# A change to a kernel

A Trainium2 kernel in Tile. Each change is traced through the code before it is run; then its result is given, and at the end why.

## The inputs

From the reference program:

~~~python
D_MODEL = 1024
BATCH = 1
SEQ = 2048
DEPTH = 1
GLA_HEADS = 4
GLA_DK = 32
GLA_DV = 64
GLA_RANK = 16
GLA_TAU = 16.0
GLA_CHUNK = 64
SWA_HEADS = 8
SWA_KV_HEADS = 2
SWA_HD = 64
WINDOW = 128
BLOCK = 128
N_BUCKETS = 32
MAX_DISTANCE = 128
CONV_CH = 256
CONV_WIDTH = 31
D_FF = 2816
FFN_CONV_WIDTH = 3
EPS = 1e-6
GLA_QK = GLA_HEADS * GLA_DK
GLA_V = GLA_HEADS * GLA_DV
SWA_Q = SWA_HEADS * SWA_HD
SWA_KV = SWA_KV_HEADS * SWA_HD
D_MIX = GLA_V + SWA_Q + CONV_CH
IN_SPLITS = (GLA_QK, GLA_QK, GLA_V, GLA_RANK, GLA_V, SWA_Q, SWA_KV, SWA_KV, CONV_CH, CONV_CH)
D_IN = GLA_QK + GLA_QK + GLA_V + GLA_RANK + GLA_V + SWA_Q + SWA_KV + SWA_KV + CONV_CH + CONV_CH
kernel_name = "hymba_gla_swa_conformer_convffn"
_first_inputs = setup_inputs
_narrow_inputs = setup_inputs
~~~

The reference program's inputs, by name, type and shape:

~~~text
x: float32 [1, 2048, 1024]
attn_norm_g: float32 [1, 1024]
w_in: float32 [1, 1024, 2064]
gla_w_a2: float32 [1, 16, 128]
gla_b_a: float32 [1, 128]
gla_out_g: float32 [1, 256]
swa_q_g: float32 [1, 64]
swa_k_g: float32 [1, 64]
swa_sinks: float32 [1, 8]
rel_bias: float32 [32, 8]
conv_dw_w: float32 [1, 31, 256]
conv_dw_b: float32 [1, 256]
conv_ln_g: float32 [1, 256]
conv_ln_b: float32 [1, 256]
branch_scale: float32 [1, 1024]
w_out: float32 [1, 1024, 1024]
ffn_norm_g: float32 [1, 1024]
w_up: float32 [1, 1024, 5632]
ffn_conv_w: float32 [1, 3, 5632]
ffn_conv_b: float32 [1, 5632]
w_down: float32 [1, 2816, 1024]
~~~

## The kernel

This version passes the check below. Parts that the changes do not touch are left out, as marked.

~~~python
import math
from contextlib import ExitStack
import concourse.bass as bass
import concourse.tile as tile
from concourse import bass_utils, mybir
from concourse.masks import make_identity
from concourse._compat import with_exitstack
F32 = mybir.dt.float32
F32R = mybir.dt.float32r
U8 = mybir.dt.uint8
BF16 = mybir.dt.bfloat16
AF = mybir.ActivationFunctionType
ALU = mybir.AluOpType
AX = mybir.AxisListType
P = 128
S = 2048
DM = 1024
KD = DM // P
T = 512
NT = T // P
NCH = S // T
EPS = 1e-6
NEG = -1e30
GH, GDK, GDV, GC, TAU = 4, 32, 64, 64, 16.0
SH, SKV, SHD, BLK = 8, 2, 64, 128
CW = 31
DFF = 2816
NF = DFF // P
NPR = NF // 2
NUP = 2 * DFF // P
O_QA, O_KA, O_VA, O_Z, O_R = 0, 128, 256, 512, 528
O_QB, O_KB, O_VB, O_CA, O_CG = 784, 1296, 1424, 1552, 1808
R_BA, R_OG, R_DWB, R_LG, R_LB, R_BS, R_QG, R_KG, R_AG, R_DW = 0, 1, 3, 5, 7, 9, 17, 18, 19, 27
N_CST = R_DW + 2 * CW
NTMP = 4
CP = (40, 2.0, 39.0)
def f32(ap):
    return ap.bitcast(F32)
@with_exitstack
def hymba_layer(
    ctx: ExitStack,
    tc: tile.TileContext,
# ... lines 43 to 46 left out
):
    nc = tc.nc
    pe, act, dve, pool, sp = nc.tensor, nc.scalar, nc.vector, nc.gpsimd, nc.sync
    act.preload_act_table_set("natural_log_exp_and_others")
    x_d = x[0]
    out_d = out[0]
    w_in_d, w_out_d, w_up_d, w_down_d = w_in[0], w_out[0], w_up[0], w_down[0]
    x2_d = tc.dram_tile([S, DM], F32, name="x2_d")
    e_d = tc.dram_tile([SH, 384], F32, name="e_d")
    cp = ctx.enter_context(tc.tile_pool(name="cp", bufs=1))
    wp = {}
    hpool = ctx.enter_context(tc.tile_pool(name="hpool", bufs=1))
    psA = ctx.enter_context(tc.tile_pool(name="psA", bufs=4, space=bass.MemoryType.PSUM))
    psB = ctx.enter_context(tc.tile_pool(name="psB", bufs=4, space=bass.MemoryType.PSUM))
    def bankA(n):
        return psA.tile([P, T], F32, tag="a", name=n)
    def bankB(n):
        return psB.tile([P, T], F32, tag="b", name=n)
    def piece(parts, scale, n):
        st = wp["st"].tile([P, T], F32, tag="st", name="st_" + n)
        for dst, src in parts:
            sp.dma_start(out=dst(st), in_=src)
        hl = wp["hl"].tile([P, 2, T], F32R, tag="hl", name="hl_" + n)
        if scale is None:
            act.activation(out=hl[:, 0, :], in_=st, func=AF.Copy)
            dve.tensor_tensor(out=hl[:, 1, :], in0=st, in1=f32(hl[:, 0, :]), op=ALU.subtract)
# ... lines 73 to 77 left out
    def split(dst_h, dst_l, src):
        act.activation(out=dst_h, in_=src, func=AF.Copy)
        dve.tensor_tensor(out=dst_l, in0=src, in1=f32(dst_h), op=ALU.subtract)
    def mm3(ps, aH, aL, bH, bL, first, last):
        pe.matmul(ps, aH, bH, start=first, stop=False)
        pe.matmul(ps, aH, bL, start=False, stop=False)
        pe.matmul(ps, aL, bH, start=False, stop=last)
    ident = cp.tile([P, P], F32, name="ident")
    make_identity(nc, ident)
    mhalf = cp.tile([P, 16], F32, name="mhalf")
    dve.memset(mhalf, -0.5)
    def rstd_of(dst, ss, n, scale):
        pool.tensor_scalar(out=dst, in0=ss, scalar1=scale, scalar2=EPS, op0=ALU.mult, op1=ALU.add)
        pool.tensor_tensor(out=dst, in0=dst, in1=mhalf[:, 0:n], op=ALU.pow)
    def norm_load(xp, src_ap, n):
        xt = xp.tile([P, DM], F32, tag="xn", name=f"xn_{n}")
        sp.dma_start(out=xt, in_=src_ap)
        return xt
    def norm_stat(xp, xt, n):
        ss = xp.tile([P, 4], F32, tag="ss", name=f"ss_{n}")
        for hf in range(2):
            hs = slice(hf * T, (hf + 1) * T)
            sq = xp.tile([P, T], BF16, tag="xq", name=f"xq_{n}_{hf}", bufs=1)
            act.activation(out=sq, in_=xt[:, hs], func=AF.Square, accum_out=ss[:, hf:hf + 1])
        pool.tensor_tensor(out=ss[:, 2:3], in0=ss[:, 0:1], in1=ss[:, 1:2], op=ALU.add)
        rstd_of(ss[:, 3:4], ss[:, 2:3], 1, 1.0 / DM)
        return ss
    def norm_scale(xt, ss, fast=False):
        if fast:
            dve.tensor_scalar(out=xt, in0=xt, scalar1=ss[:, 3:4], scalar2=None, op0=ALU.mult)
        else:
            act.activation(out=xt, in_=xt, func=AF.Copy, scale=ss[:, 3:4])
    def norm_transpose(xt, t, hT, n):
        for hf in range(2):
            tp = bankB(f"xtp_{n}_{hf}")
            for k in range(4):
                kk = hf * 4 + k
                pe.transpose(tp[:, k * P:(k + 1) * P], xt[:, kk * P:(kk + 1) * P], ident)
            tv = tp.rearrange("p (k q) -> p k q", q=P)
            split(hT[:, 4 * hf:4 * hf + 4, 0, t * P:(t + 1) * P],
                  hT[:, 4 * hf:4 * hf + 4, 1, t * P:(t + 1) * P], tv)
    def norm_events(xp, src, t, hT, n, p0, p1, p2):
        h = {}
        def ld():
            h["x"] = norm_load(xp, src, n)
        return [(p0, ld), (p1, lambda: h.update(ss=norm_stat(xp, h["x"], n))),
                (p1 + 2, lambda: norm_scale(h["x"], h["ss"])), (p2, lambda: norm_transpose(h["x"], t, hT, n))]
    def sigmoid_exp(dst, src):
        act.activation(out=dst, in_=src, func=AF.Abs)
        act.activation(out=dst, in_=dst, func=AF.Exp, scale=-1.0)
        act.activation(out=dst, in_=dst, func=AF.Ln, bias=1.0)
        dve.scalar_tensor_tensor(out=dst, in0=src, scalar=0.0, in1=dst, op0=ALU.min, op1=ALU.subtract)
        act.activation(out=dst, in_=dst, func=AF.Exp)
    fcw = cp.tile([P, 4 * NUP + KD], F32, name="fcw")
    with ExitStack() as p1:
        c1 = p1.enter_context(tc.tile_pool(name="c1", bufs=1))
        cst = c1.tile([P, N_CST], F32, name="cst")
        bt = c1.tile([P, SH, 2 * BLK], F32, name="bt")
        negsink = c1.tile([P, SH], F32, name="negsink")
        wz = c1.tile([P, KD, 32], F32R, name="wz")
        wa2 = c1.tile([32, P], F32, name="wa2")
        kg = c1.tile([P, 1], F32, name="kg")
        gmask = c1.tile([P, GH, P], U8, name="gmask")
        smask = c1.tile([P, 256], F32, name="smask")
        kz = c1.tile([P, 2, 2, (NT + 1) * BLK], F32R, name="kz")
        vp = c1.tile([P, NT + 1, 2, 192], F32R, name="vp")
        attn_b = c1.tile([P, GH, P], F32, name="attn")
        qbd = c1.tile([P, GH, P], F32, name="qbd")
        st_b = [c1.tile([P, GH * GDV], F32, name=f"st{i}") for i in range(2)]
        halo = c1.tile([P, 2, CW - 1], F32, name="halo")
        wp["st"] = p1.enter_context(tc.tile_pool(name="wst", bufs=3))
        wp["hl"] = p1.enter_context(tc.tile_pool(name="whl", bufs=4))
        xp = p1.enter_context(tc.tile_pool(name="xp", bufs=2))
        ip = p1.enter_context(tc.tile_pool(name="ip", bufs=1))
        mixp = p1.enter_context(tc.tile_pool(name="mixp", bufs=1))
        resp = p1.enter_context(tc.tile_pool(name="resp", bufs=2))
        at = p1.enter_context(tc.tile_pool(name="at", bufs=1))
        def tmp(n):
            return at.tile([P, T], F32, tag="tmp", name=n, bufs=NTMP)
        xpro = mixp.tile([P, KD, 2, T], F32, tag="mix", name="xpro")
# ... lines 158 to 163 left out
        def setup_ag():
            tp = bankB("ag_tp")
            pe.transpose(tp[:, 0:KD], ag_rows, ident[0:KD, 0:KD])
            dve.tensor_copy(cst[:, R_AG:R_AG + KD], tp[:, 0:KD])
# ... lines 168 to 188 left out
        def setup_ffn():
            for h in range(2):
                nr = 2 * NUP + KD * h
                fr = tmp(f"fr{h}")[0:nr, 0:P]
                if h == 0:
                    sp.dma_start(out=fr, in_=ffn_conv_w[0, 0:2, :].rearrange("w (r p) -> (w r) p", p=P))
                else:
                    sp.dma_start(out=fr[0:NUP], in_=ffn_conv_w[0, 2, :].rearrange("(r p) -> r p", p=P))
                    sp.dma_start(out=fr[NUP:2 * NUP], in_=ffn_conv_b.rearrange("o (r p) -> (o r) p", p=P))
                    sp.dma_start(out=fr[2 * NUP:nr], in_=ffn_norm_g.rearrange("o (r p) -> (o r) p", p=P))
                tp = bankB(f"fr_tp{h}")
                pe.transpose(tp[:, 0:nr], fr, ident[0:nr, 0:nr])
                dve.tensor_copy(fcw[:, 2 * NUP * h:2 * NUP * h + nr], tp[:, 0:nr])
        def setup_z():
            zst = tmp("zst")[:, 0:KD * 16].rearrange("p (k c) -> p k c", c=16)
            sp.dma_start(out=zst, in_=w_in_d[:, O_Z:O_Z + 16].rearrange("(k p) c -> p k c", p=P))
            dve.tensor_tensor(out=zst, in0=zst, in1=cst[:, R_AG:R_AG + KD].unsqueeze(2).broadcast_to([P, KD, 16]),
                              op=ALU.mult)
            split(wz[:, :, 0:16], wz[:, :, 16:32], zst)
            for s in range(2):
                sp.dma_start(out=wa2[16 * s:16 * s + 16, :], in_=gla_w_a2[0])
        def setup_bias():
            for s in range(2):
                sp.dma_start(out=negsink.rearrange("p (j s) -> p j s", s=2)[:, :, s],
                             in_=swa_sinks[:, 4 * s:4 * s + 4].broadcast_to([P, 4]))
            dve.tensor_scalar(out=negsink, in0=negsink, scalar1=-1.0, scalar2=None, op0=ALU.mult)
            rb_oh = tmp("rb_oh")
            rb, oh = rb_oh[0:32, 0:SH], rb_oh[0:32, P:2 * P]
            sp.dma_start(out=oh, in_=onehot)
            for s in range(2):
                sp.dma_start(out=rb.rearrange("b (j s) -> b j s", s=2)[:, :, s], in_=rel_bias[:, 4 * s:4 * s + 4])
            ep = bankB("e_ps")
            pe.matmul(ep[0:SH, 0:P], rb, oh, start=True, stop=True)
            es = tmp("es")[0:SH, 0:384]
            dve.memset(es, NEG)
            dve.tensor_copy(es[:, P:2 * P], ep[0:SH, 0:P])
            sp.dma_start(out=e_d, in_=es)
            btr = at.tile([P, SH, 2 * BLK], F32, tag="s", name="btr")
            sp.dma_start(out=btr, in_=bass.AP(tensor=e_d.tensor, offset=e_d.offset,
                                              ap=[[1, P], [384, SH], [1, 2 * BLK]]))
            flip = tmp("flip")[:, 0:P]
            dve.memset(flip, 0.0)
            pool.affine_select(out=flip, in_=flip, pattern=[[1, P]], compare_op=ALU.not_equal, fill=1.0,
                               base=1 - P, channel_multiplier=1)
            for i in range(4):
                fp = bankB(f"flip{i}")
                pe.matmul(fp, flip, btr[:, 2 * i:2 * i + 2, :].rearrange("p h w -> p (h w)"), start=True, stop=True)
                dve.tensor_copy(bt[:, 2 * i:2 * i + 2, :].rearrange("p h w -> p (h w)"), fp)
        def setup_masks():
            gm = tmp("gm")[:, 0:P]
            pool.memset(gm, 1.0)
            pool.affine_select(out=gm, in_=gm, pattern=[[1, P]], compare_op=ALU.is_ge, fill=0.0,
                               base=0, channel_multiplier=-1)
            pool.memset(gm[0:GC, GC:P], 0.0)
            for h in range(GH):
                pool.tensor_copy(gmask[:, h, :], gm)
            pool.memset(smask, 1.0)
            pool.memset(smask.rearrange("p (c t) -> p c t", t=GC)[:, :, 0:1], 0.0)
        def setup_zeros():
            for b in [attn_b, qbd, halo] + st_b:
                pool.memset(b, 0.0)
            pool.memset(f32(kz), 0.0)
            pool.memset(f32(vp), 0.0)
        def cols(o, w, d):
            return lambda k: (lambda st: st[:, d:d + w], w_in_d[k * P:(k + 1) * P, o:o + w])
        def in_proj(c, hT, d, p0):
            steps = []
            def group(specs, chan, n, evac):
                st = {}
                def one(k):
                    if k == 0:
                        st["b"] = [bankA(f"ip_{c}_{n}{i}") for i in range(4)]
                    banks = st["b"]
                    hl = piece([s(k) for s in specs], cst[:, R_AG + k:R_AG + k + 1], f"{n}{c}_{k}")
                    for i in range(4):
                        sl = slice(i * P, (i + 1) * P)
                        if chan:
                            mm3(banks[i], hl[:, 0, sl], hl[:, 1, sl], hT[:, k, 0, :], hT[:, k, 1, :],
                                k == 0, k == KD - 1)
                        else:
                            mm3(banks[i], hT[:, k, 0, sl], hT[:, k, 1, sl], hl[:, 0, :], hl[:, 1, :],
                                k == 0, k == KD - 1)
                    if k == KD - 1:
                        evac(banks)
                for k in range(KD):
                    steps.append(lambda k=k: one(k))
            def z_step():
                zb = bankB(f"z{c}")
                for k in range(KD):
                    for j in range(2):
                        pe.matmul(zb[0:32, :], wz[:, k, :], hT[:, k, j, :],
                                  start=(k == 0 and j == 0), stop=(k == KD - 1 and j == 1))
                zs = at.tile([32, T], F32, tag="tmp", name=f"zs{c}", bufs=NTMP)
                act.copy(zs, zb[0:32, :])
                d["z"] = zs
            def ev_b(b):
                qk = ip.tile([P, 2, T], F32, tag="qk", name=f"qk{c}")
                act.activation(out=qk[:, 0, :], in_=b[0], func=AF.Copy, scale=GDK ** -0.5)
                dve.tensor_copy(qk[:, 1, :], b[1])
                rs = ip.tile([P, 2, T], F32, tag="rs", name=f"rs{c}")
                for i in range(2):
                    sg = at.tile([P, T], F32, tag="tmp", name=f"sgr{c}_{i}", bufs=NTMP)
                    sigmoid_exp(sg, b[2 + i])
                    dve.scalar_tensor_tensor(out=rs[:, i, :], in0=sg, scalar=cst[:, R_OG + i:R_OG + i + 1],
                                             in1=b[2 + i], op0=ALU.mult, op1=ALU.mult)
                d["qk"], d["rs"] = qk, rs
            def ev_c(b):
                d["kv"], d["va"] = [], []
                for t in range(NT):
                    a = ip.tile([P, 256], F32, tag="kv", name=f"kv{c}_{t}", bufs=4)
                    v = ip.tile([P, 256], F32, tag="va", name=f"va{c}_{t}", bufs=4)
                    act.copy(a, b[t][:, 0:256])
                    dve.tensor_copy(v, b[t][:, 256:512])
                    d["va"].append(v)
                    d["kv"].append(a)
            def ev_d(b):
                d["q"] = []
                for t in range(NT):
                    q = ip.tile([P, T], F32, tag="q", name=f"q{c}_{t}", bufs=4)
                    act.copy(q, b[t])
                    d["q"].append(q)
            def ev_a(b):
                d["u"] = []
                for i in range(2):
                    u = ip.tile([P, CW - 1 + T], F32, tag=f"u{i}", name=f"u{c}_{i}")
                    pool.tensor_copy(u[:, 0:CW - 1], halo[:, i, :])
                    sg = at.tile([P, T], F32, tag="tmp", name=f"sgc{c}_{i}", bufs=NTMP)
                    sigmoid_exp(sg, b[2 + i])
                    dve.tensor_tensor(out=u[:, CW - 1:], in0=b[i], in1=sg, op=ALU.mult)
                    pool.tensor_copy(halo[:, i, :], u[:, T:T + CW - 1])
                    d["u"].append(u)
            group([cols(O_QA, 256, 0), cols(O_R, 256, 256)], True, "gB", ev_b)
            group([cols(O_KB, 256, 0), cols(O_VA, 256, 256)], False, "gC", ev_c)
            group([cols(O_QB, 512, 0)], False, "gD", ev_d)
            group([cols(O_CA, 512, 0)], True, "gA", ev_a)
            ev = [(p0 + i + 0.1, f) for i, f in enumerate(steps)]
            if c == 0:
                ev = [(p if i < 24 else p - p0 - 24 + 100, f) for i, (p, f) in enumerate(ev)]
            ev.append((p0 + 9.2, z_step))
            ev.append((p0 + 11.2, lambda: gla_gates(c, d)))
            for t in range(NT):
                ev.append((p0 + 18 + t, lambda t=t: k_norm_a(c, t, d["kv"][t])))
            return ev
        def k_norm_a(c, t, a):
            sq = at.tile([P, P], F32, tag="ksq", name=f"ksq{c}_{t}")
            st = at.tile([P, 4], F32, tag="kst", name=f"kst{c}_{t}", bufs=2)
            act.activation(out=sq, in_=a[:, 0:P], func=AF.Square)
            dve.tensor_reduce(out=st[:, 0:2], in_=sq.rearrange("p (s d) -> p s d", d=SHD), axis=AX.X, op=ALU.add)
            rstd_of(st[:, 2:4], st[:, 0:2], 2, 1.0 / SHD)
            av = a[:, 0:P].rearrange("p (s d) -> p s d", d=SHD)
            pool.tensor_tensor(out=av, in0=av, in1=st[:, 2:4].unsqueeze(2).broadcast_to([P, 2, SHD]), op=ALU.mult)
        def k_norm_b(c, t, a):
            if t == 0 and c > 0:
                dve.tensor_copy(kz[:, :, :, 0:BLK], f32(kz[:, :, :, NT * BLK:]))
                pool.tensor_copy(vp[:, 0, :, :], f32(vp[:, NT, :, :]))
            tp = bankB(f"ktp{c}_{t}")
            pe.transpose(tp[:, 0:P], a[:, 0:P], ident)
            bs = slice((t + 1) * BLK, (t + 2) * BLK)
            for s in range(2):
                ps = slice(s * SHD, (s + 1) * SHD)
                act.activation(out=kz[ps, 0, s, bs], in_=tp[ps, 0:P], func=AF.Copy, scale=kg[ps, :])
                dve.scalar_tensor_tensor(out=kz[ps, 1, s, bs], in0=tp[ps, 0:P], scalar=kg[ps, :],
                                         in1=f32(kz[ps, 0, s, bs]), op0=ALU.mult, op1=ALU.subtract)
            vv = a[:, P:2 * P].rearrange("p (s d) -> p s d", d=SHD)
            dH = vp[:, t + 1, 0, :].rearrange("p (g d) -> p g d", d=SHD)[:, 0::2, :]
            dL = vp[:, t + 1, 1, :].rearrange("p (g d) -> p g d", d=SHD)[:, 0::2, :]
            split(dH, dL, vv)
        def gla_gates(c, d):
            lg = bankB(f"lg{c}")
            pe.matmul(lg, wa2, d["z"], start=True, stop=True)
            ba = cst[:, R_BA:R_BA + 1]
            t0 = at.tile([P, T], F32, tag="tmp", name=f"gt0_{c}", bufs=NTMP)
            t1 = at.tile([P, T], F32, tag="tmp", name=f"gt1_{c}", bufs=NTMP)
            act.activation(out=t0, in_=lg, func=AF.Abs, bias=ba)
            dve.tensor_scalar(out=t1, in0=lg, scalar1=ba, scalar2=0.0, op0=ALU.add, op1=ALU.min)
            act.activation(out=t0, in_=t0, func=AF.Exp, scale=-1.0)
            act.activation(out=t0, in_=t0, func=AF.Ln, bias=1.0)
            pool.tensor_tensor(out=t1, in0=t1, in1=t0, op=ALU.subtract)
            bc = at.tile([P, T], F32, tag="tmp", name=f"gbc_{c}", bufs=NTMP)
            for i in range(2):
                hs = slice(i * 256, (i + 1) * 256)
                dve.tensor_tensor_scan(out=bc[:, hs], data0=smask, data1=t1[:, hs], initial=0.0,
                                       op0=ALU.mult, op1=ALU.add)
            e1 = at.tile([P, T], F32, tag="tmp", name=f"e1_{c}", bufs=NTMP)
            e2 = at.tile([P, T], F32, tag="e2", name=f"e2_{c}")
            dec = at.tile([P, T // GC], F32, tag="dec", name=f"dec_{c}")
            qk = d["qk"]
            act.activation(out=e1, in_=bc, func=AF.Exp, scale=1.0 / TAU)
            act.activation(out=e2, in_=bc, func=AF.Exp, scale=-1.0 / TAU)
            bv = bc.rearrange("p (n t) -> p n t", t=GC)
            pool.tensor_tensor(out=t0.rearrange("p (n t) -> p n t", t=GC), in0=bv,
                               in1=bv[:, :, GC - 1:GC].broadcast_to([P, T // GC, GC]), op=ALU.subtract)
            act.activation(out=t0, in_=t0, func=AF.Exp, scale=-1.0 / TAU)
            pool.tensor_copy(dec, e1.rearrange("p (n t) -> p n t", t=GC)[:, :, GC - 1])
            dve.tensor_tensor(out=qk[:, 0, :], in0=e1, in1=qk[:, 0, :], op=ALU.mult)
            dve.tensor_tensor(out=e2, in0=e2, in1=qk[:, 1, :], op=ALU.mult)
            dve.tensor_tensor(out=qk[:, 1, :], in0=t0, in1=qk[:, 1, :], op=ALU.mult)
            d["g"] = (qk[:, 0, :], e2, qk[:, 1, :], dec)
        def gla_steps(c, d, mix):
            gm = at.tile([P, 2, T], F32, tag="gm", name=f"gm{c}")
            w = [{} for _ in range(NT)]
            def g1(t):
                qd, ki, kt, dec = d["g"]
                ts = slice(t * P, (t + 1) * P)
                ap = bankB(f"ga{c}_{t}")
                for h in range(GH):
                    hs = slice(h * GDK, (h + 1) * GDK)
                    act.copy(qbd[hs, h, :], qd[hs, ts])
                dp = bankB(f"gd{c}_{t}")
                pe.transpose(dp[:, 256:256 + P], kt[:, ts], ident)
                pe.matmul(ap, ki[:, ts], qbd.rearrange("p h i -> p (h i)"), start=True, stop=True)
                kts = at.tile([P, P], F32, tag="kts", name=f"kts{c}_{t}")
                act.copy(kts, dp[:, 256:256 + P])
                dve.copy_predicated(attn_b.rearrange("p h i -> p (h i)"), gmask.rearrange("p h i -> p (h i)"), ap)
                w[t].update(dp=dp, kts=kts)
            def g2(t):
                qd, ki, kt, dec = d["g"]
                va, dp, kts = d["va"][t], w[t]["dp"], w[t]["kts"]
                op = bankB(f"go{c}_{t}")
                dS = [dp[:, 0:256], op[:, 256:512]]
                for n in range(2):
                    ns = slice(n * GC, (n + 1) * GC)
                    pe.matmul(dS[n], kts[ns, :], va[ns, :], start=True, stop=True)
                for h in range(GH):
                    pe.matmul(op[:, h * GDV:(h + 1) * GDV], attn_b[:, h, :], va[:, h * GDV:(h + 1) * GDV],
                              start=(h == 0), stop=False, skip_group_check=True)
                for n in range(2):
                    cur, nx = st_b[n], st_b[1 - n]
                    ns = slice(n * GC, (n + 1) * GC)
                    pe.matmul(op[ns, 0:256], qd[:, t * P + n * GC:t * P + (n + 1) * GC], cur,
                              start=False, stop=True, skip_group_check=True)
                    for h in range(GH):
                        hs = slice(h * GDK, (h + 1) * GDK)
                        vs = slice(h * GDV, (h + 1) * GDV)
                        dve.scalar_tensor_tensor(out=nx[hs, vs], in0=cur[hs, vs],
                                                 scalar=dec[hs, 2 * t + n:2 * t + n + 1],
                                                 in1=dS[n][hs, vs], op0=ALU.mult, op1=ALU.add)
                sq = at.tile([P, 256], F32, tag="osq", name=f"osq{c}_{t}")
                ss = at.tile([P, 8], F32, tag="oss", name=f"oss{c}_{t}", bufs=2)
                act.activation(out=sq, in_=op[:, 0:256], func=AF.Square)
                dve.tensor_reduce(out=ss[:, 0:4], in_=sq.rearrange("p (h v) -> p h v", v=GDV), axis=AX.X, op=ALU.add)
                rstd_of(ss[:, 4:8], ss[:, 0:4], 4, 1.0 / GDV)
                w[t].update(sq=sq, ss=ss, op=op)
            def g2b(t):
                sq, ss, op = w[t]["sq"], w[t]["ss"], w[t]["op"]
                dve.tensor_tensor(out=sq.rearrange("p (h v) -> p h v", v=GDV),
                                  in0=op[:, 0:256].rearrange("p (h v) -> p h v", v=GDV),
                                  in1=ss[:, 4:8].unsqueeze(2).broadcast_to([P, GH, GDV]), op=ALU.mult)
            def g3(t):
                ts = slice(t * P, (t + 1) * P)
                otr = bankB(f"otr{c}_{t}")
                for i in range(2):
                    pe.transpose(otr[:, i * P:(i + 1) * P], w[t]["sq"][:, i * P:(i + 1) * P], ident)
                dve.tensor_tensor(out=gm[:, :, ts], in0=otr[:, 0:256].rearrange("p (i q) -> p i q", q=P),
                                  in1=d["rs"][:, :, ts], op=ALU.mult)
            def fin():
                for i in range(2):
                    split(mix[:, i, 0, :], mix[:, i, 1, :], gm[:, i, :])
            return g1, g2, g2b, g3, fin
        def q_norm(c, t, q):
            sq = at.tile([P, T], F32, tag="tmp", name=f"qsq{c}_{t}", bufs=NTMP)
            st = at.tile([P, 16], F32, tag="qst", name=f"qst{c}_{t}", bufs=2)
            act.activation(out=sq, in_=q, func=AF.Square)
            dve.tensor_reduce(out=st[:, 0:8], in_=sq.rearrange("p (h d) -> p h d", d=SHD), axis=AX.X, op=ALU.add)
            rstd_of(st[:, 8:16], st[:, 0:8], 8, 1.0 / SHD)
            return sq, st
        def q_scale(q, sq, st):
            dve.tensor_tensor(out=sq.rearrange("p (j s d) -> p s j d", s=2, d=SHD),
                              in0=q.rearrange("p (s j d) -> p s j d", s=2, d=SHD),
                              in1=st[:, 8:16].rearrange("p (s j) -> p s j", s=2).unsqueeze(3).broadcast_to([P, 2, 4, SHD]),
                              op=ALU.mult)
        def swa_steps(c, t, d, mix):
            w = {}
            first = c == 0 and t == 0
            o0 = BLK if first else 0
            wd = 2 * BLK - o0
            combos = [(s, kb) for s in range(2) for kb in range(o0 // BLK, 2)]
            def s1():
                w["qn"], w["st"] = q_norm(c, t, d["q"][t])
            def s1b():
                q_scale(d["q"][t], w["qn"], w["st"])
            def s2():
                tp = bankB(f"qtp{c}_{t}")
                for j in range(4):
                    pe.transpose(tp[:, j * P:(j + 1) * P], w["qn"][:, j * P:(j + 1) * P], ident)
                qT = at.tile([P, 2, T], F32R, tag="qT", name=f"qT{c}_{t}")
                split(qT[:, 0, :], qT[:, 1, :], tp)
                s_sb = at.tile([P, SH, 2 * BLK], F32, tag="s", name=f"s{c}_{t}")
                st = at.tile([P, 4, SH], F32, tag="sst", name=f"sst{c}_{t}", bufs=2)
                for j in range(4):
                    sp_ = bankB(f"sc{c}_{t}_{j}")
                    so = sp_[:, 0:2 * wd]
                    js = slice(j * P, (j + 1) * P)
                    ks = slice(t * BLK + o0, (t + 2) * BLK)
                    mm3(so, qT[:, 0, js], qT[:, 1, js], kz[:, 0, :, ks], kz[:, 1, :, ks], True, True)
                    for s in range(2):
                        h = 2 * j + s
                        dve.tensor_tensor_reduce(out=s_sb[:, h, o0:], in0=sp_[:, s * wd:(s + 1) * wd],
                                                 in1=bt[:, h, o0:], scale=1.0, scalar=NEG,
                                                 op0=ALU.add, op1=ALU.max, accum_out=st[:, 0, h:h + 1])
                dve.scalar_tensor_tensor(out=st[:, 0, :], in0=st[:, 0, :], scalar=-1.0, in1=negsink,
                                         op0=ALU.mult, op1=ALU.min)
                dve.tensor_tensor(out=st[:, 1, :], in0=st[:, 0, :], in1=negsink, op=ALU.subtract)
                act.activation(out=st[:, 1, :], in_=st[:, 1, :], func=AF.Exp)
                for h in range(SH):
                    act.activation(out=s_sb[:, h, o0:], in_=s_sb[:, h, o0:], func=AF.Exp,
                                   bias=st[:, 0, h:h + 1], accum_out=st[:, 2, h:h + 1])
                dve.tensor_tensor(out=st[:, 2, :], in0=st[:, 2, :], in1=st[:, 1, :], op=ALU.add)
                dve.reciprocal(out=st[:, 3, :], in_=st[:, 2, :])
                for h in [2 * j + s for s in range(2) for j in range(4)]:
                    act.activation(out=s_sb[:, h, o0:], in_=s_sb[:, h, o0:], func=AF.Copy, scale=st[:, 3, h:h + 1])
                w["sv"] = s_sb.rearrange("p (j s) w -> p j s w", s=2)
            def s3t(i):
                s, kb = combos[i]
                tp = bankB(f"ptp{c}_{t}_{s}{kb}")
                for j in range(4):
                    pe.transpose(tp[:, j * P:(j + 1) * P], w["sv"][:, j, s, kb * BLK:(kb + 1) * BLK], ident)
                pT = at.tile([P, 2, T], F32R, tag="pT", name=f"pT{c}_{t}_{s}{kb}", bufs=2)
                split(pT[:, 0, :], pT[:, 1, :], tp)
                w[i] = pT
            def s3m(i):
                s, kb = combos[i]
                if i == 0:
                    w["op"] = bankB(f"so{c}_{t}")
                op, pT = w["op"], w[i]
                vs = slice(s * SHD, s * SHD + P)
                mm3(op, vp[:, t + kb, 0, vs], vp[:, t + kb, 1, vs], pT[:, 0, :], pT[:, 1, :],
                    i == 0, i == len(combos) - 1)
                if i == len(combos) - 1:
                    ts = slice(t * P, (t + 1) * P)
                    split(mix[:, 2:6, 0, ts], mix[:, 2:6, 1, ts], op.rearrange("p (j q) -> p j q", q=P))
            n = len(combos)
            s3 = []
            for i in range(n + 1):
                def step(i=i):
                    if i >= 2:
                        s3m(i - 2)
                    if i < n:
                        s3t(i)
                    if i == n:
                        s3m(n - 1)
                s3.append(step)
            return s1, s1b, s2, s3
        def conv_steps(c, d, mix):
            ys = [None, None]
            def tap(i, k):
                u = d["u"][i]
                wc = cst[:, R_DW + i * CW + k:R_DW + i * CW + k + 1]
                if k == 0:
                    ys[i] = at.tile([P, T], F32, tag=f"y{i}", name=f"y{c}_{i}")
                    dve.tensor_scalar(out=ys[i], in0=u[:, 0:T], scalar1=wc, scalar2=cst[:, R_DWB + i:R_DWB + i + 1],
                                      op0=ALU.mult, op1=ALU.add)
                else:
                    dve.scalar_tensor_tensor(out=ys[i], in0=u[:, k:k + T], scalar=wc, in1=ys[i],
                                             op0=ALU.mult, op1=ALU.add)
            yn_t = {}
            def c1_(t):
                ts = slice(t * P, (t + 1) * P)
                tp = bankB(f"cy{c}_{t}")
                for i in range(2):
                    pe.transpose(tp[:, i * P:(i + 1) * P], ys[i][:, ts], ident)
                bn = at.tile([P, 12], F32, tag="bn", name=f"bn{c}_{t}", bufs=2)
                dve.bn_stats(bn[:, 0:6], tp[:, 0:256])
                dve.bn_aggr(bn[:, 6:8], bn[:, 0:6])
                rstd_of(bn[:, 8:9], bn[:, 7:8], 1, 1.0)
                yn_t[t] = (tp, bn)
            def c1b(t):
                tp, bn = yn_t[t]
                yn = at.tile([P, 256], F32, tag="yn", name=f"yn{c}_{t}")
                dve.tensor_scalar(out=yn, in0=tp[:, 0:256], scalar1=bn[:, 6:7], scalar2=bn[:, 8:9],
                                  op0=ALU.subtract, op1=ALU.mult)
                yn_t[t] = yn
            def c2_(t):
                ts = slice(t * P, (t + 1) * P)
                tq = bankB(f"cz{c}_{t}")
                z = at.tile([P, 2, P], F32, tag="cz", name=f"cz{c}_{t}")
                sg = at.tile([P, 2, P], F32, tag="csg", name=f"csg{c}_{t}")
                for i in range(2):
                    isl = slice(i * P, (i + 1) * P)
                    pe.transpose(tq[:, isl], yn_t[t][:, isl], ident)
                    dve.tensor_scalar(out=z[:, i, :], in0=tq[:, isl], scalar1=cst[:, R_LG + i:R_LG + i + 1],
                                      scalar2=cst[:, R_LB + i:R_LB + i + 1], op0=ALU.mult, op1=ALU.add)
                sigmoid_exp(sg.rearrange("p i q -> p (i q)"), z.rearrange("p i q -> p (i q)"))
                pool.tensor_tensor(out=z, in0=z, in1=sg, op=ALU.mult)
                split(mix[:, 6:8, 0, ts], mix[:, 6:8, 1, ts], z)
            return tap, c1_, c1b, c2_
        def attention(c, d, mix):
            ev = []
            g1, g2, g2b, g3, gfin = gla_steps(c, d, mix)
            tap, c1_, c1b, c2_ = conv_steps(c, d, mix)
            for t in range(NT):
                ev.append((0.5 + 1.5 * t, lambda t=t: k_norm_b(c, t, d["kv"][t])))
                ev.append((1 + 5 * t, lambda t=t: g1(t)))
                ev.append((3 + 5 * t, lambda t=t: g2(t)))
                ev.append((5.2 + 5 * t, lambda t=t: g2b(t)))
                ev.append((6.5 + 5 * t, lambda t=t: g3(t)))
                s1, s1b, s2, s3 = swa_steps(c, t, d, mix)
                ev.append((0.2 + 9 * t, s1))
                ev.append((2.2 + 9 * t, s1b))
                ev.append((5 + 11 * t, s2))
                for i, f in enumerate(s3):
                    ev.append((11.5 + 11 * t + i, f))
                ev.append((CP[0] + CP[1] * t, lambda t=t: c1_(t)))
                ev.append((CP[0] + CP[1] * t + 1.5, lambda t=t: c1b(t)))
                ev.append((CP[0] + CP[1] * t + 3, lambda t=t: c2_(t)))
            ev.append((23.6, gfin))
            for k in range(CW):
                for i in range(2):
                    tp0 = 0.3 if c else 8.3
                    ev.append((tp0 + (2 * k + i) * (CP[2] - tp0) / (2 * CW), lambda i=i, k=k: tap(i, k)))
            return ev
        def out_proj(c, mix):
            steps = []
            st = {}
            def one(h, k):
                hs = slice(h * T, (h + 1) * T)
                if k == 0:
                    st["b"] = [bankA(f"op{c}_{h}{t}") for t in range(NT)]
                banks = st["b"]
                if 2 <= k < 6:
                    parts = []
                    for s in range(2):
                        r0 = 256 + (4 * s + k - 2) * SHD
                        parts.append((lambda st, s=s: st[s * SHD:(s + 1) * SHD, :], w_out_d[r0:r0 + SHD, hs]))
                else:
                    r0 = k * P
                    parts = [(lambda st: st, w_out_d[r0:r0 + P, hs])]
                hl = piece(parts, cst[:, R_BS + k:R_BS + k + 1], f"wo{c}_{h}_{k}")
                for t in range(NT):
                    ts = slice(t * P, (t + 1) * P)
                    mm3(banks[t], mix[:, k, 0, ts], mix[:, k, 1, ts], hl[:, 0, :], hl[:, 1, :],
                        k == 0, k == KD - 1)
                if k == KD - 1:
                    for t in range(NT):
                        r0 = c * T + t * P
                        xr = resp.tile([P, T], F32, tag="xr", name=f"xr{c}_{h}_{t}")
                        sp.dma_start(out=xr, in_=x_d[r0:r0 + P, hs])
                        dve.tensor_tensor(out=xr, in0=banks[t], in1=xr, op=ALU.add)
                        sp.dma_start(out=x2_d[r0:r0 + P, hs], in_=xr)
            for h in range(2):
                for k in range(KD):
                    steps.append(lambda h=h, k=k: one(h, k))
            return steps
        def run(a_ev, b_ev):
            for _, _, f in sorted([(p, i, f) for i, (p, f) in enumerate(list(b_ev) + list(a_ev))],
                                  key=lambda e: (e[0], e[1])):
                f()
        def new_hT(n):
            return hpool.tile([P, KD, 2, T], F32R, tag="hT", name=n)
        hT = new_hT("hT0")
        for t in range(NT):
            if t == 1:
                setup_ag()
            norm_scale(x0[t], norm_stat(xp, x0[t], f"0_{t}"), fast=True)
            norm_transpose(x0[t], t, hT, f"0_{t}")
        d = {}
        ip0 = in_proj(0, hT, d, 0)
        run([(1.5, setup_vectors), (3.5, setup_z), (5.5, setup_zeros), (6.5, setup_masks), (12.5, setup_bias), (22.5, setup_ffn)],
            [e for e in ip0 if e[0] < 100])
        pend = None
        for c in range(NCH):
            mix = mixp.tile([P, KD, 2, T], F32R, tag="mix", name=f"mix{c}")
            b_ev = []
            if pend is not None:
                b_ev += [(i + 0.1, f) for i, f in enumerate(out_proj(*pend))]
            dn = {}
            if c + 1 < NCH:
                hT = new_hT(f"hT{c + 1}")
                src, r0 = x_d, (c + 1) * T
            else:
                hT = new_hT("h2T0")
                src, r0 = x2_d, 0
            for t in range(NT):
                if c == 0:
                    pp = ((-2, -1, 7.6, 8.6)[t], (1.3, 2.3, 9.3, 10.3)[t], (7.5, 8.5, 12.2, 13.2)[t])
                else:
                    pp = ((-2, -1, 7, 10)[t], 3 * t + 1.3, 3 * t + 5.3)
                b_ev += norm_events(xp, src[r0 + t * P:r0 + (t + 1) * P, :], t, hT, f"{c + 1}_{t}", *pp)
            if c + 1 < NCH:
                b_ev += in_proj(c + 1, hT, dn, 16 if c else 14)
            if c == 0:
                b_ev += [(p - 100, f) for p, f in ip0 if p >= 100]
            run(attention(c, d, mix), b_ev)
            pend = (c, mix)
            d = dn
        for f in out_proj(*pend):
            f()
    with ExitStack() as p2:
        def pool2(name, bufs):
            return p2.enter_context(tc.tile_pool(name=name, bufs=bufs, reuse_waits="tile"))
# ... lines 679 to 682 left out
        c2 = pool2("c2", 1)
        xp = pool2("xp2", 2)
        accp = pool2("accp", 2)
        hpool2 = pool2("hpool2", 1)
        tails = c2.tile([P, NUP, 2], F32, name="tails")
        dve.memset(tails, 0.0)
        def cwt(w, ct):
            return fcw[:, w * NUP + ct:w * NUP + ct + 1]
        def load_acc(c):
            acc = accp.tile([P, NT, DM], F32, tag="acc", name=f"acc{c}")
            for t in range(NT):
                r0 = c * T + t * P
                sp.dma_start(out=acc[:, t, :], in_=x2_d[r0:r0 + P, :])
            return acc
        def up_events(c, p, hT, gs, p0):
            st = {}
            def one(k):
                if k == 0:
                    st["b"] = [bankA(f"up{c}_{p}_{i}") for i in range(4)]
                banks = st["b"]
                rows = slice(k * P, (k + 1) * P)
                hl = piece([(lambda st, s=s: st[:, s * 256:(s + 1) * 256],
                             w_up_d[rows, s * DFF + p * 256:s * DFF + (p + 1) * 256]) for s in range(2)],
                           fcw[:, 4 * NUP + k:4 * NUP + k + 1], f"wu{c}_{p}_{k}")
                for i in range(4):
                    sl = slice(i * P, (i + 1) * P)
                    mm3(banks[i], hl[:, 0, sl], hl[:, 1, sl], hT[:, k, 0, :], hT[:, k, 1, :],
                        k == 0, k == KD - 1)
            def ew():
                ys = []
                for i in range(4):
                    ct = (i // 2) * NF + 2 * p + i % 2
                    u = up.tile([P, 2 + T], F32, tag=f"u{i % 2}", name=f"fu{c}_{p}_{i}")
                    y = up.tile([P, T], F32, tag=f"y{i}", name=f"fy{c}_{p}_{i}")
# ... lines 717 to 725 left out
                for i in range(2):
                    act.activation(out=ys[i], in_=ys[i], func=AF.Silu)
                    dve.tensor_tensor(out=ys[i], in0=ys[i], in1=ys[2 + i], op=ALU.mult)
                    g = gp.tile([P, 2, T], F32R, tag=f"g{i}", name=f"g{c}_{p}_{i}")
# ... lines 730 to 756 left out
            def __init__(self, d, k):
                self.d, self.k = d, k
            def __getitem__(self, i):
                return self.d[self.k][i]
        groups = [[0, 1], [2, 3], [4, 5], [6, 7], [8, 9], [10]]
        ev = []
# ... lines 763 to 766 left out
        for c in range(NCH):
            gs = {}
            def start(c=c):
                accs[c] = load_acc(c)
                if c + 1 < NCH:
                    hts[c + 1] = (hpool2 if c % 2 == 0 else hpool).tile([P, KD, 2, T], F32R, tag="hT",
                                                                        name=f"h2T{c + 1}")
# ... lines 774 to 786 left out
                    def lazy(c=c, p=p, gs=gs, p0=0):
                        return None
# ... lines 789 to 802 left out
        for _, _, f in sorted([(p, i, f) for i, (p, f) in enumerate(flat)], key=lambda e: (e[0], e[1])):
            f()
_INS = ["x", "attn_norm_g", "w_in", "gla_w_a2", "gla_b_a", "gla_out_g", "swa_q_g", "swa_k_g",
        "swa_sinks", "rel_bias", "conv_dw_w", "conv_dw_b", "conv_ln_g", "conv_ln_b",
        "branch_scale", "w_out", "ffn_norm_g", "w_up", "ffn_conv_w", "ffn_conv_b", "w_down"]
_OUTS = [((1, 2048, 1024), "float32")]
def _bucket_onehot():
    import numpy as np
    nb, md, me = 32, 128, 16
    d = np.arange(128)[::-1]
    df = np.maximum(d, 1).astype(np.float32)
    large = me + (np.log(df / np.float32(me)) / np.float32(np.log(md / me)) * np.float32(nb - me)).astype(np.int32)
    bucket = np.where(d < me, d, np.minimum(large, nb - 1))
    return (np.arange(nb)[:, None] == bucket[None, :]).astype(np.float32)
def kernel(**inputs):
# ... lines 818 to 825 left out
    for name, a in given:
        a = _np.ascontiguousarray(a)
        arrays[f"in_{name}_dram"] = a
        args.append(nc.dram_tensor(f"in_{name}_dram", a.shape, _mybir.dt.from_np(a.dtype), kind="ExternalInput").ap())
    for i, (shape, dtype) in enumerate(_OUTS):
        dt = _mybir.dt.from_np(_np.dtype(dtype))
        args.append(nc.dram_tensor(f"out_{i}_dram", shape, dt, kind="ExternalOutput").ap())
# ... lines 833 to 838 left out
~~~

## The check

Each version is built for the chip and then run in the instruction-level simulator with its race detector on. The run must end, and the outputs must be finite and agree with the reference within bounds. A version can fail by a data race, a semaphore race, a deadlock, NaN or inf, wrong values, a read of memory that it has not written, or a refusal by the build. The simulator fills memory that was never written with NaN and refuses most reads of bytes that still belong to an earlier tile. Tile gives a tile its slot at its first write; tiles of one tag take their slots in the order in which the code first writes them, while other ready work may be reordered; a deadlock over slots is found when the kernel is built.

## Change 1, to the kernel above

~~~diff
--- before.py
+++ after.py
@@ -33,7 +33,21 @@
 R_BA, R_OG, R_DWB, R_LG, R_LB, R_BS, R_QG, R_KG, R_AG, R_DW = 0, 1, 3, 5, 7, 9, 17, 18, 19, 27
 N_CST = R_DW + 2 * CW
 NTMP = 4
-CP = (40, 2.0, 39.0)
+DEFER = {0: 0, 3: 16}
+SCHED = [
+    dict(kn=(0.5, 1.5), g=(1, 5), s1=(0.2, 9.2, 18.2, 27.2), s2=(5, 16, 27, 38), s3=(11.5, 22.5, 33.5, 44.5), s3d=1.0,
+         ln=(40, 2.0, 1.5), gfin=23.6, tap=(8.3, 39.0, 1.0), prep=((-2, -1, 7.6, 8.6), (1.3, 2.3, 9.3, 10.3), (7.5, 8.5, 12.2, 13.2)),
+         ip=14),
+    dict(kn=(0.5, 1.5), g=(1, 5), s1=(0.2, 9.2, 18.2, 27.2), s2=(5, 16, 27, 38), s3=(11.5, 22.5, 33.5, 44.5), s3d=1.0,
+         ln=(40, 2.0, 1.5), gfin=23.6, tap=(0.3, 39.0, 1.0), prep=((-2, -1, 7, 10), (1.3, 4.3, 7.3, 10.3), (5.3, 8.3, 11.3, 14.3)),
+         ip=16),
+    dict(kn=(0.5, 1.5), g=(1, 5), s1=(0.2, 9.2, 18.2, 27.2), s2=(5, 16, 27, 38), s3=(11.5, 22.5, 33.5, 44.5), s3d=1.0,
+         ln=(40, 2.0, 1.5), gfin=23.6, tap=(0.3, 39.0, 1.0), prep=((-2, -1, 7, 10), (1.3, 4.3, 7.3, 10.3), (5.3, 8.3, 11.3, 14.3)),
+         ip=16),
+    dict(kn=(0.5, 1.0), g=(1, 3.5), s1=(0.2, 3.2, 6.2, 12.2), s2=(4, 9, 20, 25), s3=(14.5, 20.5, 26, 31), s3d=1.0,
+         ln=(34, 1.0, 1.0), gfin=18, tap=(24.2, 34.0, 1.0), prep=((35.5, 35.6, 39, 40), (36.5, 37, 41, 41.5), (38.6, 39.1, 43, 43.5)),
+         ip=16),
+]
 def f32(ap):
     return ap.bitcast(F32)
 @with_exitstack
@@ -223,16 +237,18 @@
             dve.memset(es, NEG)
             dve.tensor_copy(es[:, P:2 * P], ep[0:SH, 0:P])
             sp.dma_start(out=e_d, in_=es)
-            btr = at.tile([P, SH, 2 * BLK], F32, tag="s", name="btr")
-            sp.dma_start(out=btr, in_=bass.AP(tensor=e_d.tensor, offset=e_d.offset,
-                                              ap=[[1, P], [384, SH], [1, 2 * BLK]]))
+            btrs = [at.tile([P, 4, 2 * BLK], F32, tag=f"s{s}", name=f"btr{s}") for s in range(2)]
+            for s in range(2):
+                sp.dma_start(out=btrs[s], in_=bass.AP(tensor=e_d.tensor, offset=e_d.offset + s * 4 * 384,
+                                                      ap=[[1, P], [384, 4], [1, 2 * BLK]]))
             flip = tmp("flip")[:, 0:P]
             dve.memset(flip, 0.0)
             pool.affine_select(out=flip, in_=flip, pattern=[[1, P]], compare_op=ALU.not_equal, fill=1.0,
                                base=1 - P, channel_multiplier=1)
             for i in range(4):
                 fp = bankB(f"flip{i}")
-                pe.matmul(fp, flip, btr[:, 2 * i:2 * i + 2, :].rearrange("p h w -> p (h w)"), start=True, stop=True)
+                pe.matmul(fp, flip, btrs[i // 2][:, 2 * (i % 2):2 * (i % 2) + 2, :].rearrange("p h w -> p (h w)"),
+                          start=True, stop=True)
                 dve.tensor_copy(bt[:, 2 * i:2 * i + 2, :].rearrange("p h w -> p (h w)"), fp)
         def setup_masks():
             gm = tmp("gm")[:, 0:P]
@@ -322,7 +338,7 @@
             group([cols(O_QB, 512, 0)], False, "gD", ev_d)
             group([cols(O_CA, 512, 0)], True, "gA", ev_a)
             ev = [(p0 + i + 0.1, f) for i, f in enumerate(steps)]
-            if c == 0:
+            if c in DEFER:
                 ev = [(p if i < 24 else p - p0 - 24 + 100, f) for i, (p, f) in enumerate(ev)]
             ev.append((p0 + 9.2, z_step))
             ev.append((p0 + 11.2, lambda: gla_gates(c, d)))
@@ -460,6 +476,7 @@
         def swa_steps(c, t, d, mix):
             w = {}
             first = c == 0 and t == 0
+            HS = [2 * j + s for s in range(2) for j in range(4)]
             o0 = BLK if first else 0
             wd = 2 * BLK - o0
             combos = [(s, kb) for s in range(2) for kb in range(o0 // BLK, 2)]
@@ -473,7 +490,11 @@
                     pe.transpose(tp[:, j * P:(j + 1) * P], w["qn"][:, j * P:(j + 1) * P], ident)
                 qT = at.tile([P, 2, T], F32R, tag="qT", name=f"qT{c}_{t}")
                 split(qT[:, 0, :], qT[:, 1, :], tp)
-                s_sb = at.tile([P, SH, 2 * BLK], F32, tag="s", name=f"s{c}_{t}")
+                if c == NCH - 1 and t % 2 == 1:
+                    s_sb = [xp.tile([P, DM], F32, tag="xn", name=f"s{s}_{c}_{t}").rearrange("p (j w) -> p j w", j=4)
+                            for s in range(2)]
+                else:
+                    s_sb = [at.tile([P, 4, 2 * BLK], F32, tag=f"s{s}", name=f"s{s}_{c}_{t}") for s in range(2)]
                 st = at.tile([P, 4, SH], F32, tag="sst", name=f"sst{c}_{t}", bufs=2)
                 for j in range(4):
                     sp_ = bankB(f"sc{c}_{t}_{j}")
@@ -483,26 +504,28 @@
                     mm3(so, qT[:, 0, js], qT[:, 1, js], kz[:, 0, :, ks], kz[:, 1, :, ks], True, True)
                     for s in range(2):
                         h = 2 * j + s
-                        dve.tensor_tensor_reduce(out=s_sb[:, h, o0:], in0=sp_[:, s * wd:(s + 1) * wd],
+                        dve.tensor_tensor_reduce(out=s_sb[s][:, j, o0:], in0=sp_[:, s * wd:(s + 1) * wd],
                                                  in1=bt[:, h, o0:], scale=1.0, scalar=NEG,
                                                  op0=ALU.add, op1=ALU.max, accum_out=st[:, 0, h:h + 1])
                 dve.scalar_tensor_tensor(out=st[:, 0, :], in0=st[:, 0, :], scalar=-1.0, in1=negsink,
                                          op0=ALU.mult, op1=ALU.min)
                 dve.tensor_tensor(out=st[:, 1, :], in0=st[:, 0, :], in1=negsink, op=ALU.subtract)
                 act.activation(out=st[:, 1, :], in_=st[:, 1, :], func=AF.Exp)
-                for h in range(SH):
-                    act.activation(out=s_sb[:, h, o0:], in_=s_sb[:, h, o0:], func=AF.Exp,
+                for h in HS:
+                    sv = s_sb[h % 2][:, h // 2, o0:]
+                    act.activation(out=sv, in_=sv, func=AF.Exp,
                                    bias=st[:, 0, h:h + 1], accum_out=st[:, 2, h:h + 1])
                 dve.tensor_tensor(out=st[:, 2, :], in0=st[:, 2, :], in1=st[:, 1, :], op=ALU.add)
                 dve.reciprocal(out=st[:, 3, :], in_=st[:, 2, :])
-                for h in [2 * j + s for s in range(2) for j in range(4)]:
-                    act.activation(out=s_sb[:, h, o0:], in_=s_sb[:, h, o0:], func=AF.Copy, scale=st[:, 3, h:h + 1])
-                w["sv"] = s_sb.rearrange("p (j s) w -> p j s w", s=2)
+                for h in HS:
+                    sv = s_sb[h % 2][:, h // 2, o0:]
+                    act.activation(out=sv, in_=sv, func=AF.Copy, scale=st[:, 3, h:h + 1])
+                w["sv"] = s_sb
             def s3t(i):
                 s, kb = combos[i]
                 tp = bankB(f"ptp{c}_{t}_{s}{kb}")
                 for j in range(4):
-                    pe.transpose(tp[:, j * P:(j + 1) * P], w["sv"][:, j, s, kb * BLK:(kb + 1) * BLK], ident)
+                    pe.transpose(tp[:, j * P:(j + 1) * P], w["sv"][s][:, j, kb * BLK:(kb + 1) * BLK], ident)
                 pT = at.tile([P, 2, T], F32R, tag="pT", name=f"pT{c}_{t}_{s}{kb}", bufs=2)
                 split(pT[:, 0, :], pT[:, 1, :], tp)
                 w[i] = pT
@@ -566,36 +589,39 @@
                 for i in range(2):
                     isl = slice(i * P, (i + 1) * P)
                     pe.transpose(tq[:, isl], yn_t[t][:, isl], ident)
-                    dve.tensor_scalar(out=z[:, i, :], in0=tq[:, isl], scalar1=cst[:, R_LG + i:R_LG + i + 1],
-                                      scalar2=cst[:, R_LB + i:R_LB + i + 1], op0=ALU.mult, op1=ALU.add)
+                    act.activation(out=z[:, i, :], in_=tq[:, isl], func=AF.Identity,
+                                   scale=cst[:, R_LG + i:R_LG + i + 1], bias=cst[:, R_LB + i:R_LB + i + 1])
                 sigmoid_exp(sg.rearrange("p i q -> p (i q)"), z.rearrange("p i q -> p (i q)"))
                 pool.tensor_tensor(out=z, in0=z, in1=sg, op=ALU.mult)
                 split(mix[:, 6:8, 0, ts], mix[:, 6:8, 1, ts], z)
             return tap, c1_, c1b, c2_
         def attention(c, d, mix):
             ev = []
+            q = SCHED[c]
             g1, g2, g2b, g3, gfin = gla_steps(c, d, mix)
             tap, c1_, c1b, c2_ = conv_steps(c, d, mix)
             for t in range(NT):
-                ev.append((0.5 + 1.5 * t, lambda t=t: k_norm_b(c, t, d["kv"][t])))
-                ev.append((1 + 5 * t, lambda t=t: g1(t)))
-                ev.append((3 + 5 * t, lambda t=t: g2(t)))
-                ev.append((5.2 + 5 * t, lambda t=t: g2b(t)))
-                ev.append((6.5 + 5 * t, lambda t=t: g3(t)))
+                ev.append((q["kn"][0] + q["kn"][1] * t, lambda t=t: k_norm_b(c, t, d["kv"][t])))
+                p = q["g"][0] + q["g"][1] * t
+                ev.append((p, lambda t=t: g1(t)))
+                ev.append((p + 2, lambda t=t: g2(t)))
+                ev.append((p + 4.2, lambda t=t: g2b(t)))
+                ev.append((p + 5.5, lambda t=t: g3(t)))
                 s1, s1b, s2, s3 = swa_steps(c, t, d, mix)
-                ev.append((0.2 + 9 * t, s1))
-                ev.append((2.2 + 9 * t, s1b))
-                ev.append((5 + 11 * t, s2))
+                ev.append((q["s1"][t], s1))
+                ev.append((q["s1"][t] + 2, s1b))
+                ev.append((q["s2"][t], s2))
                 for i, f in enumerate(s3):
-                    ev.append((11.5 + 11 * t + i, f))
-                ev.append((CP[0] + CP[1] * t, lambda t=t: c1_(t)))
-                ev.append((CP[0] + CP[1] * t + 1.5, lambda t=t: c1b(t)))
-                ev.append((CP[0] + CP[1] * t + 3, lambda t=t: c2_(t)))
-            ev.append((23.6, gfin))
+                    ev.append((q["s3"][t] + q["s3d"] * i, f))
+                p = q["ln"][0] + q["ln"][1] * t
+                ev.append((p, lambda t=t: c1_(t)))
+                ev.append((p + q["ln"][2], lambda t=t: c1b(t)))
+                ev.append((p + 2 * q["ln"][2], lambda t=t: c2_(t)))
+            ev.append((q["gfin"], gfin))
+            t0, t1, e = q["tap"]
             for k in range(CW):
                 for i in range(2):
-                    tp0 = 0.3 if c else 8.3
-                    ev.append((tp0 + (2 * k + i) * (CP[2] - tp0) / (2 * CW), lambda i=i, k=k: tap(i, k)))
+                    ev.append((t0 + (t1 - t0) * ((2 * k + i) / (2.0 * CW)) ** e, lambda i=i, k=k: tap(i, k)))
             return ev
         def out_proj(c, mix):
             steps = []
@@ -642,9 +668,9 @@
             norm_scale(x0[t], norm_stat(xp, x0[t], f"0_{t}"), fast=True)
             norm_transpose(x0[t], t, hT, f"0_{t}")
         d = {}
-        ip0 = in_proj(0, hT, d, 0)
+        ipc = in_proj(0, hT, d, 0)
         run([(1.5, setup_vectors), (3.5, setup_z), (5.5, setup_zeros), (6.5, setup_masks), (12.5, setup_bias), (22.5, setup_ffn)],
-            [e for e in ip0 if e[0] < 100])
+            [e for e in ipc if e[0] < 100])
         pend = None
         for c in range(NCH):
             mix = mixp.tile([P, KD, 2, T], F32R, tag="mix", name=f"mix{c}")
@@ -659,15 +685,13 @@
                 hT = new_hT("h2T0")
                 src, r0 = x2_d, 0
             for t in range(NT):
-                if c == 0:
-                    pp = ((-2, -1, 7.6, 8.6)[t], (1.3, 2.3, 9.3, 10.3)[t], (7.5, 8.5, 12.2, 13.2)[t])
-                else:
-                    pp = ((-2, -1, 7, 10)[t], 3 * t + 1.3, 3 * t + 5.3)
+                pp = [v[t] for v in SCHED[c]["prep"]]
                 b_ev += norm_events(xp, src[r0 + t * P:r0 + (t + 1) * P, :], t, hT, f"{c + 1}_{t}", *pp)
+            if c in DEFER:
+                b_ev += [(p - 100 + DEFER[c], f) for p, f in ipc if p >= 100]
             if c + 1 < NCH:
-                b_ev += in_proj(c + 1, hT, dn, 16 if c else 14)
-            if c == 0:
-                b_ev += [(p - 100, f) for p, f in ip0 if p >= 100]
+                ipc = in_proj(c + 1, hT, dn, SCHED[c]["ip"])
+                b_ev += [e for e in ipc if e[0] < 100]
             run(attention(c, d, mix), b_ev)
             pend = (c, mix)
             d = dn
~~~

### Trace

1. The diff, hunk by hunk.
   - Constants: `CP` goes. `DEFER = {0: 0, 3: 16}` and four `SCHED` rows come in.
   - `setup_bias`: `btr` (tag "s", [P, 8, 256]) becomes `btrs`, two [P, 4, 256] tiles with tags "s0" and "s1". The DRAM offset gains `s * 4 * 384`.
   - `in_proj`: `if c == 0` becomes `if c in DEFER`.
   - `swa_steps`: `s_sb` is two tiles, taken from `xp` tag "xn" (2 slots) for chunk 3 with odd t. Head order is `HS`.
   - `c2_`: the affine moves from `dve.tensor_scalar` to `act.activation` with `AF.Identity`.
   - `attention`: positions come from `SCHED[c]`.
   - Main loop: `ip0` becomes `ipc`, prep comes from `SCHED`, and deferred steps are placed at `p - 100 + DEFER[c]`.

2. `CP` was read only in `attention` among the printed lines, and each such read is replaced. `down_events`, `kernel`, `setup_vectors` and parts of `one`, `piece` and `up_events` are left out, so nothing is claimed about them.

3. `setup_bias`. Tile s covers heads 4s..4s+3. For s=1 the largest element is 1536 + 127 + 3*384 + 255 = 3070, inside 8*384 = 3072. For i=3 the matmul reads `btrs[1][:, 2:4]`, heads 6 and 7, and the `dve.tensor_copy` after it writes `bt[:, 6:8]`; i=0 reads `btrs[0][:, 0:2]`, heads 0 and 1. Each operand is 512 contiguous columns. Two 4 KiB tags replace one 8 KiB tag, so space is unchanged.

4. Rows 0 to 2 against the old formulas. s1 was 0.2+9t: 0.2, 9.2, 18.2, 27.2. s2 was 5+11t: 5, 16, 27, 38. s3 was 11.5+11t. Prep for c=1 was 3t+1.3 and 3t+5.3. All match the literals, as do the `ip` values 14 and 16. In c=2, gates and s1(3) both stand near 27.2. If s1(3) came first, one "tmp" slot would be held while the gates take t0, t1 and bc. `e1` comes after the scan, which is the last read of t1, so four slots suffice either way.

5. Deferral. For c=0 the variable `ipc` still holds `in_proj(0)` when `if c in DEFER` runs, because the reassignment follows it; the steps land at 0.1..7.1 as before. At c=2, `ipc = in_proj(3, hT, dn, 16)` gives steps 0..23 at 16.1..39.1, and steps 24..31 become 100.1..107.1, filtered out by `e[0] < 100`. At c=3 there is no reassignment, so they run at 16.1..23.1. None is dropped or run twice. The closure's `d` is the `dn` of c=2, which is chunk 3's `d`, so `d["u"]` is set at 23.1; the first tap reads it at 24.2.

6. Does hT3 survive that long? `hpool` has one slot. h2T0 is first written by `norm_transpose` at 38.6, and gA reads hT3 through 23.1. The order holds. PSUM tag "a": `out_proj(2)` takes its second four banks at 8.1 and evacuates at 15.1, and gA takes four at 16.1. `u0`/`u1` for chunk 3 follow all chunk 2 taps, which ended in the previous run. `halo` was last written by `ev_a` of chunk 2, so the sequence stays correct.

7. "xn" in chunk 3. In code order: s0/s1 of t=1 at 9, s0/s1 of t=3 at 25, then loads at 35.5, 35.6, 39 and 40. Can a later tile need a slot held by work behind it? t=1 is last read by `s3t(3)` at 20.5+3 = 23.5, before 25. t=3 is last read at 31+3 = 34, before 35.5. Load 2 at 39 follows transpose 0 at 38.6, and load 3 at 40 follows transpose 1 at 39.1. Chunk 2's own "xn" tiles ended at 14.3 of its run. No cycle forms.

8. Shape and name. [P, 1024] viewed as "p (j w)" with j=4 gives w=256, equal to the other branch. `xp` is rebound to `xp2` only in phase 2, after every `s2` has run. The s0/s1 tags: t=0 written at 4, read to 17.5; t=2 written at 20. Fine.

9. Head mapping. The reduce writes `s_sb[s][:, j]` with h = 2j+s; both Exp and Copy use `s_sb[h % 2][:, h // 2]`, and `s3t` reads `w["sv"][s][:, j]`. `HS` is 0,2,4,6,1,3,5,7, a permutation of all eight, so every `st[:, 2, h]` is written before the add reads it. In chunk 0, t=0, o0=128 and combos hold only kb=1, so the unwritten half is never read.

10. GLA in chunk 3, spacing 3.5: g1 at 1, 4.5, 8, 11.5; g2 at 3, 6.5, 10, 13.5; g3 at 6.5, 10, 13.5, 17. g3(0) and g2(1) tie at 6.5, and `osq` has one slot: would g2(1) ask for it before g3(0) reads it? The sort breaks ties by index, and g3(t) is appended in iteration t, ahead of g2(t+1). The same holds at 10 and 13.5, all exact in binary. `attn_b` and `kts` are read by g2(0) at 3 and rewritten by g1(1) at 4.5. `gfin` at 18 follows g3(3) at 17.

11. PSUM tag "b", four slots, chunk 3. Long holds: dp p..p+2, op p+2..p+4.2. At 4.5 op0 is held while ap and dp1 are taken: three. `so` is held 16.5..18.5, 22.5..24.5, 28..30 and 33..35. LN tiles are held 34..35 and onward, one or two with `so`. One slot remains for each transient.

12. LN ties. c1_ at 34..37, c1b at 35..38, c2_ at 36..39. At 36 the order is c2_(0), c1b(1), c1_(2), so the single "yn" slot is read before it is rewritten. The last tap is 24.2 + 9.8*61/62 = 33.84, before 34.

13. Other chunk 3 orders. `mix3` shares one slot with mix2, whose last read is at 15.1; the first write of mix3 is at 18. "tmp": at 12.2..20 q-norms of t=2 and t=3 are held, and at 23.1 only t=3 with two `sgc`, within four. `k_norm_b` at 0.5..3.5 precedes s2(0) at 4. For prep t=2 and t=3, scale and transpose tie at 43 and 43.5, and scale is listed first. x2_d rows 0..511 were written in chunk 1's run.

14. `AF.Identity` with [P,1] scale and bias. The Trainium skill gives ACTIVATE as func(scale*in+bias), lets ScalarE read PSUM, and says identity is filler in every table set, so no function is missing. `cst` rows R_LG and R_LB are the same operands as before. The second transpose writes the bank ACT reads for i=0; the skill warns that such a pair collides, but Tile serializes two engines on one bank.

15. Weighing. Values are the same arithmetic with new order and placement. The riskiest new access is the "xn" slot reuse by the scores of t=3 and the loads after it, closed by `s3=(14.5, 20.5, 26, 31)` against s2 at 25 and prep at 35.5. The next is the late read of hT3, closed by prep 38.6. The printed lines forecast a pass.

Verdict before the run: it passes the check (chance of passing: 90 in 100).

### Result

The version passed the check.

## Why change 1 passed

A near version deadlocked:

~~~text
DeadlockException: Deadlock detected!
Tile xr3_0_2_7838 (needed by I-7839, InstDMACopy from kernel.py::651) is waiting for a slot of tag 'xr' of pool 'resp' (bufs=2); all of that tag's slots are held by xr3_0_0_7830, xr3_0_1_7834.
Tile xn_4_0_7342 (needed by I-7343, InstDMACopy from kernel.py::108) is waiting for a slot of tag 'xn' of pool 'xp' (bufs=2); all of that tag's slots are held by s0_3_3_7288, s1_3_3_7289.
Tile xn_f1_2_9562 (needed by I-9563, InstDMACopy from kernel.py::108) is waiting for a slot of tag 'xn' of pool 'xp2' (bufs=2); all of that tag's slots are held by xn_f1_0_8714, xn_f1_1_9115.
[cut]
~~~

From that version to this one:

~~~diff
--- before.py
+++ after.py
@@ -46,5 +46,5 @@
          ip=16),
     dict(kn=(0.5, 1.0), g=(1, 3.5), s1=(0.2, 3.2, 6.2, 12.2), s2=(4, 9, 20, 25), s3=(14.5, 20.5, 26, 31), s3d=1.0,
-         ln=(34, 1.0, 1.0), gfin=18, tap=(24.2, 34.0, 1.0), prep=((26, 27, 31, 32), (28, 29, 33, 34), (30.5, 31.5, 35.5, 36.5)),
+         ln=(34, 1.0, 1.0), gfin=18, tap=(24.2, 34.0, 1.0), prep=((35.5, 35.6, 39, 40), (36.5, 37, 41, 41.5), (38.6, 39.1, 43, 43.5)),
          ip=16),
 ]
~~~

In chunk 3 the score tiles of odd t borrow both slots of tag "xn" in pool `xp`, and the norm loads for the next phase want the same two slots. With `s2=(4, 9, 20, 25)` and `s3=(14.5, 20.5, 26, 31)`, the t=3 tiles `s0` and `s1` are written at 25; `s0` is last read by `s3t(1)` at 32 and `s1` by `s3t(3)` at 31 + 3 = 34. This version's prep loads at 35.5, after that read.

The near version first loads at 26 and first transposes at 30.5, with everything outside that `prep` entry equal. Its message says `xn_4_0_7342` waits for "xn" while `s0_3_3_7288` and `s1_3_3_7289` hold it. The part of the message shown does not print the rest of the cycle. Likely: the t=0 transpose at 30.5, which needs that load, stands before `s3t` at 31 to 34, and both take "b" banks, first written in code order. So the reads that free the slots queue behind work that needs them. The `xr` and `xn_f1` waits are likely downstream.

The rule, that a tag's tiles are first written in code order and that a deadlock over slots is found at build, is stated by the check. Later loads also fit: transposes at 38.6 and 39.1 precede loads at 39 and 40. The near version yields no program, so nothing reaches a chip; the simulator pass settles nothing there.

The trace in hindsight. The forecast was right. Step 7 decided it: last read at 31 + 3 = 34, first load at 35.5, and loads 39 and 40 behind transposes at 38.6 and 39.1. Step 15 named the same reuse as the riskiest access, and the near version's message shows that it can deadlock when the loads are placed earlier. Step 2 set the left-out lines aside and drew nothing from them. The result settles for this checker the doubts over tags "tmp" and "b", the late read of hT3, and `AF.Identity` reading PSUM; on a chip these are not run.

To carry over. When a schedule change lends a pool tag's slots to other tiles, compare the borrower's last read with the position of the owner's next load, and also with the consumers of that load that sit ahead of that read in code order.
